# A change to a kernel

A Trainium2 kernel in Tile. Each change is traced through the code before it is run; then its result is given, and at the end why.

## The reference

~~~python
import jax, jax.numpy as jnp
from jax import lax
import numpy as np
D_MODEL = 2048
BATCH = 1
SEQ = 512
DEPTH = 1
CHUNK = 64
HEAD_DIM = 128
N_HEADS_SB = 8
N_HEADS_FOX = 8
W_SB = N_HEADS_SB * HEAD_DIM
W_FOX = N_HEADS_FOX * HEAD_DIM
MIX_WIDTH = W_SB + W_FOX
IN_COLS = 3 * W_SB + 3 * W_FOX + N_HEADS_FOX
D_FF = 4 * D_MODEL
Q_BLOCK = 128
EPS = 1e-6
kernel_name = "hybrid_stickbreaking_fox_block"
def rmsnorm(x, g):
    xf = x.astype(jnp.float32)
    var = jnp.mean(xf * xf, axis=-1, keepdims=True)
    return (xf * lax.rsqrt(var + EPS) * g.astype(jnp.float32)).astype(x.dtype)
def head_rmsnorm(o, g):
    of = o.astype(jnp.float32)
    of = of * lax.rsqrt(jnp.mean(of * of, axis=-1, keepdims=True) + EPS)
    b, h, s, d = o.shape
    of = jnp.transpose(of, (0, 2, 1, 3)).reshape(b, s, h * d)
    return (of * g.astype(jnp.float32)).astype(o.dtype)
def split_heads(t, n_heads):
    b, s, _ = t.shape
    return jnp.transpose(t.reshape(b, s, n_heads, HEAD_DIM), (0, 2, 1, 3))
def stick_breaking_attention(q, k, v):
    seq = q.shape[2]
    scale = HEAD_DIM ** -0.5
    outs = []
    for i in range(seq // Q_BLOCK):
        end = (i + 1) * Q_BLOCK
        qb = q[:, :, i * Q_BLOCK:end]
        kb = k[:, :, :end]
        vb = v[:, :, :end]
        z = jnp.einsum('bhqd,bhkd->bhqk', qb, kb).astype(jnp.float32) * scale
        t_pos = i * Q_BLOCK + jnp.arange(Q_BLOCK)
        s_pos = jnp.arange(end)
        causal = s_pos[None, :] < t_pos[:, None]
        log_beta = jax.nn.log_sigmoid(z)
        log_keep = jnp.where(causal, jax.nn.log_sigmoid(-z), 0.0)
        rest = lax.cumsum(log_keep, axis=3, reverse=True) - log_keep
        a = jnp.where(causal, jnp.exp(log_beta + rest), 0.0)
        outs.append(jnp.einsum('bhqk,bhkd->bhqd', a.astype(v.dtype), vb))
    return jnp.concatenate(outs, axis=2)
def forgetting_attention(q, k, v, log_f):
    seq = q.shape[2]
    scale = HEAD_DIM ** -0.5
    c = lax.cumsum(log_f.astype(jnp.float32), axis=2)
    outs = []
    for i in range(seq // Q_BLOCK):
        end = (i + 1) * Q_BLOCK
        qb = q[:, :, i * Q_BLOCK:end]
        kb = k[:, :, :end]
        vb = v[:, :, :end]
        z = jnp.einsum('bhqd,bhkd->bhqk', qb, kb).astype(jnp.float32) * scale
        z = z + c[:, :, i * Q_BLOCK:end, None] - c[:, :, None, :end]
        t_pos = i * Q_BLOCK + jnp.arange(Q_BLOCK)
        s_pos = jnp.arange(end)
        causal = s_pos[None, :] <= t_pos[:, None]
        p = jax.nn.softmax(jnp.where(causal, z, -jnp.inf), axis=-1)
        outs.append(jnp.einsum('bhqk,bhkd->bhqd', p.astype(v.dtype), vb))
    return jnp.concatenate(outs, axis=2)
def setup_inputs(seed: int = 0) -> dict:
    key = jax.random.key(seed)
    ks = jax.random.split(key, 12)
    f32 = jnp.float32
    x = jax.random.normal(ks[0], (BATCH, SEQ, D_MODEL), f32)
    g_attn = 1.0 + 0.05 * jax.random.normal(ks[1], (DEPTH, D_MODEL), f32)
    w_in = jax.random.normal(ks[2], (DEPTH, D_MODEL, IN_COLS), f32) * D_MODEL ** -0.5
    b_f = jax.random.uniform(ks[3], (DEPTH, N_HEADS_FOX), f32, 1.0, 4.0)
    g_out_sb = 1.0 + 0.05 * jax.random.normal(ks[4], (DEPTH, W_SB), f32)
    g_out_fox = 1.0 + 0.05 * jax.random.normal(ks[5], (DEPTH, W_FOX), f32)
    w_out = jax.random.normal(ks[6], (DEPTH, MIX_WIDTH, D_MODEL), f32) * MIX_WIDTH ** -0.5
    g_mlp = 1.0 + 0.05 * jax.random.normal(ks[7], (DEPTH, D_MODEL), f32)
    w_up = jax.random.normal(ks[8], (DEPTH, D_MODEL, D_FF), f32) * D_MODEL ** -0.5
    w_down = jax.random.normal(ks[9], (DEPTH, D_FF, D_MODEL), f32) * D_FF ** -0.5
    g_final = 1.0 + 0.05 * jax.random.normal(ks[10], (D_MODEL,), f32)
    return {"x": x, "g_attn": g_attn, "w_in": w_in, "b_f": b_f,
            "g_out_sb": g_out_sb, "g_out_fox": g_out_fox, "w_out": w_out,
            "g_mlp": g_mlp, "w_up": w_up, "w_down": w_down, "g_final": g_final}
def reference(x, g_attn, w_in, b_f, g_out_sb, g_out_fox, w_out, g_mlp, w_up, w_down, g_final):
    o0 = 3 * W_SB
    o1 = o0 + 3 * W_FOX
    for l in range(DEPTH):
        h = rmsnorm(x, g_attn[l])
        proj = jnp.einsum('bsd,de->bse', h, w_in[l])
        qa = split_heads(proj[..., 0:W_SB], N_HEADS_SB)
        ka = split_heads(proj[..., W_SB:2 * W_SB], N_HEADS_SB)
        va = split_heads(proj[..., 2 * W_SB:o0], N_HEADS_SB)
        qf = split_heads(proj[..., o0:o0 + W_FOX], N_HEADS_FOX)
        kf = split_heads(proj[..., o0 + W_FOX:o0 + 2 * W_FOX], N_HEADS_FOX)
        vf = split_heads(proj[..., o0 + 2 * W_FOX:o1], N_HEADS_FOX)
        f_logit = proj[..., o1:].astype(jnp.float32) + b_f[l].astype(jnp.float32)
        log_f = jnp.transpose(jax.nn.log_sigmoid(f_logit), (0, 2, 1))
        o_sb = stick_breaking_attention(qa, ka, va)
        o_fox = forgetting_attention(qf, kf, vf, log_f)
        mixed = jnp.concatenate([head_rmsnorm(o_sb, g_out_sb[l]),
                                 head_rmsnorm(o_fox, g_out_fox[l])], axis=-1)
        x = x + jnp.einsum('bse,ed->bsd', mixed, w_out[l])
        h2 = rmsnorm(x, g_mlp[l])
        u = jax.nn.relu(jnp.einsum('bsd,df->bsf', h2, w_up[l]))
        x = x + jnp.einsum('bsf,fd->bsd', u * u, w_down[l])
    return rmsnorm(x, g_final)
_drawn_inputs = setup_inputs
def setup_inputs(seed=0):
    import zlib
    import numpy as np
    out = dict(_drawn_inputs(seed))
    spreads = {}
    factors = {}
    for name, (base, spread) in spreads.items():
        noise = np.random.default_rng([zlib.crc32(name.encode()), seed]).standard_normal(out[name].shape)
        drawn = base * np.exp(spread * noise) if base else spread * noise
        out[name] = __import__('jax').numpy.asarray(drawn.astype(out[name].dtype))
    for name, factor in factors.items():
        out[name] = (out[name] * factor).astype(out[name].dtype)
    return out
~~~

## The kernel

This version passes the check below. Parts that the changes do not touch are left out, as marked.

~~~python
from contextlib import ExitStack
import concourse.bass as bass
import concourse.tile as tile
from concourse import mybir
from concourse._compat import with_exitstack
from concourse.masks import make_identity
F32 = mybir.dt.float32
F32R = mybir.dt.float32r
AF = mybir.ActivationFunctionType
ALU = mybir.AluOpType
PSUM = bass.MemoryType.PSUM
P = 128
NT = 512
TB = NT // P
D = 2048
KC = D // P
NH = 8
DFF = 4 * D
EPS = 1e-6
SCALE = P ** -0.5
NEG = -1.0e30
WSB = NH * P
O1 = 6 * WSB
NU = DFF // P // 2
OFF_Q = [896, 1024, 512, 0]
OFF_T = [0, 512, 1024, 896]
@with_exitstack
def block_kernel(ctx, tc, x, g_attn, w_in, b_f, g_out_sb, g_out_fox, w_out, g_mlp, w_up, w_down, g_final, y):
    nc = tc.nc
    pe, act, dve, pool, sp = nc.tensor, nc.scalar, nc.vector, nc.gpsimd, nc.sync
# ... lines 31 to 33 left out
    cp = ctx.enter_context(tc.tile_pool(name="const", bufs=1))
    wp = ctx.enter_context(tc.tile_pool(name="w", bufs=3))
    cp.tile([P, 96], F32, name="pad0")
    pad = ctx.enter_context(tc.tile_pool(name="pad", bufs=1, side="right"))
    pad.tile([P, 120], F32, name="pad2")
    up_cm = tc.tile_pool(name="u", bufs=1, side="right")
    up = up_cm.__enter__()
    dp = ctx.enter_context(tc.tile_pool(name="dp", bufs=1, space=bass.MemoryType.DRAM))
    acc_cm = tc.tile_pool(name="acc", bufs=4, space=PSUM)
    acc = acc_cm.__enter__()
    lows = [None]
    def split(hi, lo, src, scale=None):
        if scale is None:
            ins = act.copy(hi, src)
            lows[0] = dve.tensor_tensor(lo, src, hi.bitcast(F32), op=ALU.subtract)
        else:
            ins = act.mul(hi, src, scale)
            dve.scalar_tensor_tensor(lo, src, scale, hi.bitcast(F32), op0=ALU.mult, op1=ALU.subtract)
        return ins
    def hi_lo(n):
        return [wp.tile([P, 2 * NT], F32R, tag=f"w{c}", name=f"w{c}")[:, :n] for c in "hl"]
    def load_w(src, a, b):
        raw = wp.tile([P, a, b], F32, tag="wraw", name="wraw")
        src = src if isinstance(src, list) else [src]
        for i, r in enumerate(src):
            n = b // len(src)
            sp.dma_start(raw[:, :, i * n:(i + 1) * n], r)
        out = []
        per = min(a, 2 * NT // b)
        for i in range(0, a, per):
            hi, lo = (w.rearrange("p (a b) -> p a b", a=per) for w in hi_lo(per * b))
            split(hi, lo, raw[:, i:i + per, :])
            out += [(hi[:, j, :], lo[:, j, :]) for j in range(per)]
        return out
    def mm3(out, sh, sl, mh, ml, first, last):
        pe.matmul(out, sh, mh, start=first, stop=False, skip_group_check=True)
        pe.matmul(out, sh, ml, start=False, stop=False, skip_group_check=True)
        pe.matmul(out, sl, mh, start=False, stop=last, skip_group_check=True)
    def rsqrt(out, v, a, b):
        act.activation(a, v, AF.Ln)
        act.activation(a, a, AF.Exp, scale=-0.5)
        dve.scalar_tensor_tensor(b, a, -0.5, v, op0=ALU.mult, op1=ALU.mult)
        dve.tensor_tensor(b, b, a, op=ALU.mult)
        dve.scalar_tensor_tensor(out, b, 1.5, a, op0=ALU.add, op1=ALU.mult)
    def row_rstd(ss, name):
        v = cp.tile([P, TB], F32, name=name + "v")
        dve.tensor_reduce(v, ss, axis=mybir.AxisListType.X, op=ALU.add)
        dve.tensor_scalar(v, v, 1.0 / D, EPS, op0=ALU.mult, op1=ALU.add)
        a = cp.tile([P, TB], F32, name=name + "a")
        b = cp.tile([P, TB], F32, name=name + "b")
        rsqrt(v, v, a, b)
        return v
    def along_free(trp, r, wide):
        for t in range(TB):
            dve.tensor_copy(wide[:, t * P:(t + 1) * P], r[:, t:t + 1].to_broadcast([P, P]))
        ps = trp.tile([P, NT], F32, tag="tr", name="trb")
        for t in range(TB):
            pe.transpose(ps[:, t * P:(t + 1) * P], wide[:, t * P:(t + 1) * P], ident)
        return ps
    def u_tile(c):
        return tuple(up.tile([P, NT], F32R, tag=f"u{p}{c}", name=f"u{p}") for p in "hl")
    ident = cp.tile([P, P], F32, name="ident")
    make_identity(nc, ident)
    g_rows = cp.tile([KC, P], F32, name="g_rows")
    act.dma_start(g_rows, g_attn[0].rearrange("(h p) -> h p", p=P))
    act.preload_act_table_set("natural_log_exp_and_others")
    g_in = cp.tile([P, KC], F32, name="g_in")
    g_rest = cp.tile([P, KC + 2 * NH], F32, name="g_rest")
    g_up, g_sb, g_fx = g_rest[:, :KC], g_rest[:, KC:KC + NH], g_rest[:, KC + NH:]
    bf = cp.tile([P, NH], F32, name="bf")
    cp.tile([P, 16], F32, name="pad1")
    ss1 = cp.tile([P, TB, 4], F32, name="ss1")[:, :, :2]
    ss2 = cp.tile([P, TB, 4], F32, name="ss2")
    ss3 = cp.tile([P, TB, 4], F32, name="ss3")
    mixp_cm = tc.tile_pool(name="mix", bufs=1, side="right")
    mixp = mixp_cm.__enter__()
    mixed = mixp.tile([P, 2 * NH, NT], F32, name="mixed")
    with (
        tc.tile_pool(name="hp", bufs=1) as hp,
        tc.tile_pool(name="att", bufs=1, side="right") as at,
    ):
        utri = at.tile([P, P], F32R, name="utri")
        onesr = at.tile([P, P], F32R, name="onesr")
        hH = hp.tile([P, KC, NT], F32R, name="hH")
        hL = hp.tile([P, KC, NT], F32R, name="hL")
        xq = x.rearrange("(t p) c -> p t c", p=P)
        def transpose_x(k, trp):
            c, i = divmod(k, 4)
            ps = trp.tile([P, NT], F32, tag="tr", name="tr")
            for t in range(TB):
                pe.transpose(ps[:, t * P:(t + 1) * P], mixed[:, 4 * c + t, i * P:(i + 1) * P], ident)
            return split(hH[:, k, :], hL[:, k, :], ps, g_in[:, k:k + 1])
        def accumulate_v(c0, m, steps, prepare=None, more=None):
            per = NT // m
            banks = [acc.tile([P, NT], F32, tag="acc", name="accv") for _ in range(2 if more is not None else TB // per)]
            if more is not None:
                banks += [more.tile([P, NT], F32, tag="more", name="accm") for _ in range(2)]
# ... lines 131 to 144 left out
        def take_v(ps, pairs=1):
            vs = [tuple(at.tile([P, TB, 2 * P], F32R, tag=f"v{c}", name=f"v{c}", bufs=3) for c in "hl") for _ in range(pairs)]
            for t in range(TB):
                for i, (vh, vl) in enumerate(vs):
                    split(vh[:, t, :], vl[:, t, :], ps[t][:, i * 2 * P:(i + 1) * 2 * P], r1[:, t:t + 1])
            return vs
        def project_q(c0, c, rb):
            ps = acc.tile([P, NT], F32, tag="acc", name="accq")
# ... lines 153 to 158 left out
            f = at.tile([P, NT], F32, tag="uh4", name="qf")
# ... lines 160 to 163 left out
        def wide(name, dt=F32):
            return at.tile([P, 1280], dt, tag=name, name=name)
        def scores(q, k):
            s = atp.tile([P, 1536], F32, tag="s", name="s")
            for i in (3, 2, 0, 1):
                n = (i + 1) * P
                qs = slice(i * P, (i + 1) * P)
                mm3(s[:, OFF_Q[i]:OFF_Q[i] + n], q[0][:, qs], q[1][:, qs], k[0][:, :n], k[1][:, :n], i != 0, True)
            return s[:, :1280]
        def rows(w):
            return [w[:, OFF_Q[i]:OFF_Q[i] + (i + 1) * P] for i in range(TB)]
        def causal(w, op, fill):
            for d, n in ((w[:, P:1280].rearrange("p (a b) -> p a b", b=384)[:, :, 256:], 3), (w[:, 896:1024], 1)):
                pool.affine_select(out=d, in_=d, compare_op=op, fill=fill, base=0,
                                   pattern=[[0, n], [-1, P]] if n > 1 else [[-1, P]], channel_multiplier=1)
        def weigh(h, v, hc, w, gv, left=2):
            pt = atp.tile([P, 1536], F32, tag="s", name="pt")
# ... lines 181 to 187 left out
            if left == 0:
                oq = atp.tile([P, 1536], F32, tag="s", name="oq")
                o, q = oq[:, :NT], oq[:, NT:2 * NT]
            else:
                o, q = atp.tile([P, NT], F32, tag="o", name="o"), None
# ... lines 193 to 196 left out
            if left == 0:
                os_, ra = (at.tile([P, NT], F32, name=f"{c}_last") for c in ("os", "ra"))
            else:
                os_ = at.tile([P, NT], F32, tag="ul4", name="os")
                ra = at.tile([P, NT], F32, tag="uh5", name="ra")
            if left == 1:
                n1 = at.tile([P, 2 * NT], F32, tag="vh", name="n1", bufs=3)
                n2 = at.tile([P, 2 * NT], F32R, tag="vl", name="n2", bufs=3)
# ... lines 205 to 211 left out
            if q is None:
                q = atp.tile([P, NT], F32, tag="o", name="ssq")
# ... lines 214 to 232 left out
        def attend_fox(h, v, hc, q, k):
            ck = atp.tile([P, NT], F32, tag="o", name="ck")
            pe.matmul(ck, nsel[:, h, :], ckT, start=True, stop=True)
            cb = at.tile([P, NT], F32, tag="ul5", name="cb")
# ... lines 237 to 242 left out
            ml = at.tile([P, P], F32, tag="ml", name="ml")
# ... lines 244 to 255 left out
        def v_columns(h):
            return 2 * WSB + h * P if h < NH else o0 + 2 * WSB + (h - NH) * P
        with tc.tile_pool(name="tr0", bufs=2, space=PSUM) as trp:
            def columns(out, v, n):
                ps = trp.tile([P, NT], F32, tag="tr", name="trg")
                pe.transpose(ps[:, :n], v, ident[:n, :n])
                dve.tensor_copy(out, ps[:, :n])
            def column_vectors(out, *rows):
                n = sum(r.shape[0] for r in rows)
                v = at.tile([n, P], F32, tag="rows", name="rows")
                i = 0
                for r in rows:
                    act.dma_start(v[i:i + r.shape[0], :], r)
                    i += r.shape[0]
                columns(out, v, n)
            X_AT = {0: 1, 1: 1, 2: 2, 4: 2, 6: 2, 8: 4, 12: 4}
# ... lines 272 to 290 left out
            psr = along_free(trp, r1, at.tile([P, NT], F32, tag="uh4", name="rw"))
            rb = at.tile([P, NT], F32, name="rb")
            rbq = at.tile([P, NT], F32, name="rbq")
            act.copy(rb, psr)
            act.mul(rbq, psr, SCALE)
            s = at.tile([P, P], F32, tag="uh5", name="tri")
# ... lines 297 to 299 left out
            one = at.tile([P, P], F32, tag="ul5", name="one")
            pool.memset(one, 1.0)
            dve.tensor_copy(onesr, one)
            nsel = at.tile([2 * NH, NH, P], F32R, name="nsel")
# ... lines 304 to 309 left out
        with tc.tile_pool(name="attp", bufs=1, space=PSUM) as atp:
            fl = at.tile([P, TB, NH], F32, name="fl")
            chl = at.tile([P, TB, 2 * NH], F32, name="chl")
            cr = at.tile([P, TB, NH], F32R, name="cr")
            cq = at.tile([P, TB, NH], F32, name="cq")
            lf = at.tile([P, TB, 2 * NH], F32R, name="lf")
            fe = at.tile([P, TB, NH], F32, name="fe")
# ... lines 317 to 324 left out
            cps = atp.tile([P, TB, 2 * NH], F32, tag="o", name="cps")
# ... lines 326 to 334 left out
            cT = atp.tile([2 * NH, NT], F32, tag="o", name="cT")
            for t in range(TB):
                pe.transpose(cT[:, t * P:(t + 1) * P], chl[:, t, :], ident)
            ckT = at.tile([2 * NH, NT], F32R, name="ckT")
            act.copy(ckT, cT)
            for n in range(0, 2 * NH, 2):
                def project(i):
                    h = order[n + i]
                    e = (o0 if h >= NH else 0) + h % NH * P
                    return project_q(e, 2 * i, rbq), project_q(e + WSB, 2 * i + 1, rb)
                def attend(i, qk):
                    h = order[n + i]
                    with tc.high_priority():
                        (attend_fox if h >= NH else attend_sb)(h % NH, v, i, *qk)
# ... lines 349 to 357 left out
    form = ctx.enter_context(tc.tile_pool(name="form", bufs=1, reuse_waits="tile"))
    F = {p: tuple(form.tile([P, KC // 2, 2 * P], F32R, tag=f"f{c}{p}", name=f"f{c}{p}") for c in "hl") for p in range(1, 8)}
    xp_cm = tc.tile_pool(name="xp", bufs=1, reuse_waits="tile")
    xp = xp_cm.__enter__()
    trp_cm = tc.tile_pool(name="tr1", bufs=4, space=PSUM, reuse_waits="tile")
    trp = trp_cm.__enter__()
    xd = [dp.tile([P, TB, NT], F32, name=f"xd{n}") for n in range(4)]
    def a_form(p, c, out):
        a11, a21, a12, a22 = (c[:, :, i, j:j + 2 * P] for i in range(2) for j in (0, 2 * P))
        if p == 5:
            dve.tensor_tensor(a22, a21, a22, op=ALU.add)
        if p == 6:
            dve.tensor_tensor(a22, a22, a11, op=ALU.subtract)
        if p == 7:
            dve.tensor_tensor(a21, a11, a21, op=ALU.subtract)
        if p == 3:
            dve.tensor_tensor(a12, a12, a22, op=ALU.subtract)
        split(*out, {1: a11, 2: a12, 5: a22, 6: a22, 4: a22, 7: a21, 3: a12}[p])
    A_ORDER = (1, 4, 5, 6, 2, 7, 3)
    for n in range(4):
        ns = slice(n * NT, (n + 1) * NT)
        ps = [acc.tile([P, NT], F32, tag="acc", name="acco") for _ in range(TB)]
        x2 = xp.tile([P, TB, NT], F32, tag="x2", name="x2")
        for k0 in range(0, 2 * NH, 2):
# ... lines 382 to 389 left out
            for t in range(TB):
                ts = slice(t * P, (t + 1) * P)
                for i in range(2):
                    mm3(ps[t], ms[i][0][:, ts], ms[i][1][:, ts], *w[i], k0 + i == 0, k0 + i == 2 * NH - 1)
        for t in range(TB):
            dve.tensor_tensor(x2[:, t, :], x2[:, t, :], ps[t], op=ALU.add)
            junk = xp.tile([P, NT], F32, tag="junk", name="junk")
            act.activation(junk, x2[:, t, :], AF.Square, accum_out=ss2[:, t, n:n + 1])
        hr = xp.tile([P, 2, 2, NT], F32, tag="hr", name="hr")
        for i in range(4):
            tr = trp.tile([P, NT], F32, tag="tr", name="tr1")
            for t in range(TB):
                pe.transpose(tr[:, t * P:(t + 1) * P], x2[:, t, i * P:(i + 1) * P], ident)
            k = 4 * n + i
            act.mul(hr[:, i // 2, i % 2, :], tr, g_up[:, k:k + 1])
        sp.dma_start(xd[n], x2)
        for p in A_ORDER:
            a_form(p, hr, [f[:, 2 * n:2 * n + 2, :] for f in F[p]])
    mixp_cm.__exit__(None, None, None)
    up_cm.__exit__(None, None, None)
    xp_cm.__exit__(None, None, None)
    trp_cm.__exit__(None, None, None)
    acc_cm.__exit__(None, None, None)
    v2 = cp.tile([P, TB], F32, name="v2")
    dve.tensor_reduce(v2, ss2, axis=mybir.AxisListType.X, op=ALU.add)
    dve.tensor_scalar(v2, v2, 1.0 / D, EPS, op0=ALU.mult, op1=ALU.add)
    ev = cp.tile([P, TB], F32, name="ev")
    dve.scalar_tensor_tensor(ev, v2, EPS, v2, op0=ALU.mult, op1=ALU.mult)
    rw = ctx.enter_context(tc.tile_pool(name="rw", bufs=5, side="right", reuse_waits="tile"))
    sg_cm = tc.tile_pool(name="sg", bufs=2, reuse_waits="tile")
    sg = sg_cm.__enter__()
    ups_cm = tc.tile_pool(name="ups", bufs=1, space=PSUM, reuse_waits="tile")
    ups = ups_cm.__enter__()
    GROUPS = [(0, 2)] + [(u, 4) for u in range(2, NU - 2, 4)]
    ufd = {}
    for u0, n in GROUPS:
        t_ = {p: dp.tile([P, 2, n, 2 * P], F32, name=f"ufd{p}_{u0}") for p in range(1, 8)}
        for j in range(0, n, 2):
            ufd[u0 + j] = {p: t_[p][:, :, j:j + 2, :] for p in t_}
            ufd[u0, n] = t_
    usd = [dp.tile([P, 2, 2, NT], F32, name=f"usd{u}") for u in range(2)]
    class Unit:
        def __init__(self, u):
            self.u = u
            cols = slice(2 * u * P, 2 * (u + 1) * P)
            rows_ = w_up.rearrange("(a i p) f -> i p a f", i=2, p=P)
            if u == 0:
                self.b = [[wp.tile([P, KC // 2, P], F32, tag="wraw", name="wq") for _ in range(2)] for _ in range(1)]
                for j in range(2):
                    sp.dma_start(self.b[0][j], rows_[0][:, :, j * P:(j + 1) * P])
            else:
                self.b = []
            for i in range(len(self.b), 2):
                raw = rw.tile([P, KC // 2, 2 * P], F32, tag="rw", name="wu")
                sp.dma_start(raw, rows_[i][:, :, cols])
                self.b.append([raw[:, :, j * P:(j + 1) * P] for j in range(2)])
            self.A, self.B, self.C = (ups.tile([P, NT], F32, tag=c, name=f"ps{c}", bufs=n)[:, :2 * P]
                                      for c, n in (("a", 3), ("b", 2), ("c", 3)))
            if u % 2 == 0:
                hidden[0] = sg.tile([P, 2, 2, NT], F32, tag="c", name="c")
            self.pair = hidden[0]
            self.c = hidden[0][:, u % 2]
        def product(self, p):
            (b11, b12), (b21, b22) = self.b
            if p == 5:
                dve.tensor_tensor(b11, b12, b11, op=ALU.subtract)
            if p == 6:
                dve.tensor_tensor(b11, b22, b11, op=ALU.subtract)
            if p == 4:
                dve.tensor_tensor(b21, b21, b11, op=ALU.subtract)
            if p == 7:
                dve.tensor_tensor(b12, b22, b12, op=ALU.subtract)
            hi, lo = (w.rearrange("p (a b) -> p a b", b=P) for w in hi_lo(2 * NT))
            split(hi, lo, {1: b11, 2: b21, 5: b11, 6: b11, 4: b21, 7: b12, 3: b22}[p])
            ps = {1: self.A, 6: self.A, 7: self.A, 4: self.A, 2: self.B, 5: self.C, 3: self.C}[p]
            for a in range(KC // 2):
                mm3(ps, hi[:, a, :], lo[:, a, :], F[p][0][:, a, :], F[p][1][:, a, :], a == 0 and p in (1, 2, 5), a == KC // 2 - 1)
            t1, t2 = slice(0, 2 * P), slice(2 * P, NT)
            if p in (1, 6, 7):
                self.m = sg.tile([P, 2 * P], F32, tag=f"m{p}", name=f"s{p}")
                act.copy(self.m, self.A)
                if p == 6:
                    self.m6 = self.m
                if p == 1:
                    self.m1 = self.m
            if p == 7:
                dve.tensor_tensor(self.c[:, 1, t2], self.m, self.C, op=ALU.add)
            if p == 2:
                dve.tensor_tensor(self.c[:, 0, t1], self.m1, self.B, op=ALU.add)
            if p == 4:
                act.copy(self.c[:, 0, t2], self.A)
            if p == 3:
                dve.tensor_tensor(self.c[:, 1, t1], self.m6, self.C, op=ALU.add)
                act.activation(self.c, self.c, AF.Relu)
                act.activation(self.c, self.c, AF.Square)
    def store_form(p, c, dst):
        st = sg.tile([P, 2, 2, 2 * P], F32R, tag="st", name="st")
        a_form(p, c, (st[:, 0], st[:, 1]))
        sp.dma_start(dst, st.bitcast(F32))
    hidden = {}
    todo = []
    old = None
    for u in range(NU + 1):
        new = Unit(u) if u < NU else None
        for who, p in ((new, 1), (old, 4), (new, 5), (new, 6), (old, 3), (new, 2), (new, 7)):
            if who is None:
                continue
            who.product(p)
            if todo:
                store_form(*todo.pop(0))
            if p == 3 and who.u % 2 == 1 and who.u < NU - 2:
                todo += [(q, who.pair, ufd[who.u - 1][q]) for q in A_ORDER]
        old = new
    for u in range(2):
        for h in range(2):
            st = sg.tile([P, 2, NT], F32R, tag="st", name="su")
            split(st[:, 0], st[:, 1], hidden[0][:, u, h])
            sp.dma_start(usd[u][:, :, h, :], st.bitcast(F32))
    sg_cm.__exit__(None, None, None)
    ups_cm.__exit__(None, None, None)
    SUM_AT = {2: 1, 4: 5, 7: 6, 3: 2, 5: 7, 6: 4}
    UF_AT = {1: 1, 2: 5, 5: 6, 6: 2, 4: 7, 7: 4, 3: 3}
    ORDER = (1, 2, 5, 6, 4, 7, 3)
    QUADS = [[2, 3], [4, 7]]
    M = {p: form.tile([P, 2, 2, NT], F32, tag=f"fl{SUM_AT[p]}", name=f"m{p}") for p in SUM_AT}
    def x2(t, n):
        return M[QUADS[t // 2][n // 2]][:, t % 2, n % 2, :]
    sp_ = ctx.enter_context(tc.tile_pool(name="spare", bufs=1, reuse_waits="tile"))
    dps_cm = tc.tile_pool(name="dps", bufs=2, space=PSUM, reuse_waits="tile")
    dps = dps_cm.__enter__()
    mps_cm = tc.tile_pool(name="mps", bufs=1, space=PSUM, reuse_waits="tile")
    mps = mps_cm.__enter__()
    M1 = [mps.tile([P, 2, NT], F32, name=f"m1{db}") for db in range(2)]
    uf = {}
    def load_uf(p, group):
        uf[p] = form.tile([P, 2, group[1], 2 * P], F32R, tag=f"fh{UF_AT[p]}", name=f"uf{p}")
        sp.dma_start(uf[p].bitcast(F32), ufd[group][p])
    def load_b(group, db):
        u0, n = group
        rows_ = w_down[2 * u0 * P:2 * (u0 + n) * P].rearrange("(u s p) c -> s p u c", s=2, p=P)
        b = []
        for j in range(2):
            for s in range(2):
                t_ = rw.tile([P, n, NT], F32, tag="rw", name="wd")
                c0 = j * 2 * NT + db * NT
                sp.dma_start(t_, rows_[s][:, :, c0:c0 + NT])
                b.append(t_)
        return b
    def product(p, b, db, n, first):
        b11, b21, b12, b22 = b
        if p == 5:
            dve.tensor_tensor(b11, b12, b11, op=ALU.subtract)
        if p == 6:
            dve.tensor_tensor(b11, b22, b11, op=ALU.subtract)
        if p == 4:
            dve.tensor_tensor(b21, b21, b11, op=ALU.subtract)
        if p == 7:
            dve.tensor_tensor(b12, b22, b12, op=ALU.subtract)
        src = {1: b11, 2: b21, 5: b11, 6: b11, 4: b21, 7: b12, 3: b22}[p]
        ps = M1[db] if p == 1 else dps.tile([P, 2, NT], F32, tag="dps", name="accd")
        for u0 in range(0, n, 2):
            hi, lo = (w.rearrange("p (a b) -> p a b", a=2) for w in hi_lo(2 * NT))
            split(hi, lo, src[:, u0:u0 + 2, :])
            for t in range(2):
                ts = slice(t * P, (t + 1) * P)
                for u in range(2):
                    mm3(ps[:, t, :], uf[p][:, 0, u0 + u, ts], uf[p][:, 1, u0 + u, ts], hi[:, u, :], lo[:, u, :],
                        u0 + u == 0 and (first or p != 1), u0 + u == n - 1)
        if p == 1:
            return
        if first and p in (5, 6):
            act.copy(M[p][:, :, db, :], ps)
        else:
            dve.tensor_tensor(M[p][:, :, db, :], M[p][:, :, db, :], ps, op=ALU.add)
    for p in ORDER:
        load_uf(p, GROUPS[0])
    for p, t0, j in ((2, 0, 0), (4, 1, 0), (7, 1, 1), (3, 0, 1)):
        for db in range(2):
            sp.dma_start(M[p][:, :, db, :], xd[2 * j + db][:, 2 * t0:2 * t0 + 2, :])
        for t in range(2):
            act.mul(M[p][:, t], M[p][:, t], v2[:, 2 * t0 + t:2 * t0 + t + 1])
    dve.tensor_tensor(M[4], M[4], M[7], op=ALU.subtract)
    ws, us, late = {}, [None, None], []
    def last_weights(n, at_):
        raw = rw.tile([P, 4, NT], F32, tag="rw", name="wl")
        f = 2 * (NU - 2)
        sp.dma_start(raw, w_down[f * P:(f + 4) * P, n * NT:(n + 1) * NT].rearrange("(a p) c -> p a c", p=P))
        for u in range(2):
            t_ = at_[u]([P, 2, 2, NT], f"ws{n}_{u}")
            ws[n, u] = (t_[:, 0], t_[:, 1])
            split(t_[:, 0], t_[:, 1], raw[:, 2 * u:2 * u + 2, :])
    def in_form(p):
        return lambda shape, name: form.tile(shape, F32R, tag=f"fh{UF_AT[p]}", name=name)
    def in_spare(tag):
        return lambda shape, name: sp_.tile(shape, F32R, tag=tag, name=name)
    def last_hidden(u, at_):
        t_ = at_([P, 2, 2, NT], f"us{u}")
        sp.dma_start(t_.bitcast(F32), usd[u])
        us[u] = (t_[:, 0], t_[:, 1])
    for g, group in enumerate(GROUPS):
        for db in range(2):
            if g == len(GROUPS) - 1 and db == 1:
                last_hidden(0, in_spare("us0"))
                last_weights(0, [in_spare("ws0"), in_spare("ws1")])
            b = load_b(group, db)
            for p in ORDER:
                product(p, b, db, group[1], g == 0)
                if db == 1 and g < len(GROUPS) - 1:
                    load_uf(p, GROUPS[g + 1])
    last_low = lows[0]
    last_hidden(1, in_form(1))
    def closing(db, *sums):
        for o, a, b_ in sums:
            dve.tensor_tensor(*(M1[db] if i == 1 else M[i][:, :, db, :] for i in (o, a, b_)), op=ALU.add)
    def last_product(t, n, pool_, tag):
        ts = slice(t * P, (t + 1) * P)
        ps = pool_.tile([P, NT], F32, tag=tag, name="acce")
        for i in range(4):
            wh, wl = ws[n, i // 2]
            mm3(ps, *(h[:, i % 2, ts] for h in us[i // 2]), wh[:, i % 2, :], wl[:, i % 2, :], i == 0, i == 3)
        ins = dve.tensor_tensor(x2(t, n), x2(t, n), ps, op=ALU.add)
        junk = sp_.tile([P, NT], F32, tag="junk", name="junk3")
        act.activation(junk, x2(t, n), AF.Square, accum_out=ss3[:, t, n:n + 1])
        if (t, n) != (TB - 1, 3):
            pool.tensor_tensor(x2(t, n), x2(t, n), gf[:, n * NT:(n + 1) * NT], op=ALU.mult)
        return ins
    def last_row(t):
        v, a, b_ = (cp.tile([P, 1], F32, name=f"{c}3{t}") for c in "vab")
# ... lines 618 to 633 left out
        else:
# ... lines 635 to 637 left out
            dve.tensor_scalar(x2(t, 2), x2(t, 2), v, None, op0=ALU.mult)
            for n, q in ((0, sp), (3, act), (2, sp), (1, act)):
                q.dma_start(rows_[:, n * NT:(n + 1) * NT], x2(t, n))
    with tc.issue_after(last_low.ins):
        last_weights(1, [in_form(2), in_form(5)])
        for db in range(2):
            closing(db, (2, 2, 1), (6, 6, 1))
        for n in (2, 3):
            closing(n - 2, (3, 3, 6), (3, 3, 5))
            last_weights(n, [in_form(6), in_form(4)] if n == 2 else [in_form(7), in_form(3)])
    mps_cm.__exit__(None, None, None)
    dps_cm.__exit__(None, None, None)
    tps = ctx.enter_context(tc.tile_pool(name="tps", bufs=4, space=PSUM, reuse_waits="tile"))
    acc = ctx.enter_context(tc.tile_pool(name="acc2", bufs=4, space=PSUM, reuse_waits="tile"))
    gf = form.tile([P, D], F32, tag="fl3", name="gf")
# ... lines 653 to 657 left out
    for db in range(2):
# ... lines 659 to 666 left out
_INS = ["x", "g_attn", "w_in", "b_f", "g_out_sb", "g_out_fox", "w_out", "g_mlp", "w_up", "w_down", "g_final"]
_OUTS = [((1, 512, 2048), "float32")]
def kernel(**inputs):
# ... lines 670 to 676 left out
    for name in _INS:
        a = _np.ascontiguousarray(inputs[name])
        arrays[f"in_{name}_dram"] = a
        args.append(nc.dram_tensor(f"in_{name}_dram", a.shape, _mybir.dt.from_np(a.dtype), kind="ExternalInput").ap())
    for i, (shape, dtype) in enumerate(_OUTS):
        dt = _mybir.dt.from_np(_np.dtype(dtype))
        args.append(nc.dram_tensor(f"out_{i}_dram", shape, dt, kind="ExternalOutput").ap())
# ... lines 684 to 689 left out
~~~

## The check

Each version is built for the chip and then run in the instruction-level simulator with its race detector on. The run must end, and the outputs must be finite and agree with the reference within bounds. A version can fail by a data race, a semaphore race, a deadlock, NaN or inf, wrong values, a read of memory that it has not written, or a refusal by the build. The simulator fills memory that was never written with NaN and refuses most reads of bytes that still belong to an earlier tile. Tile gives a tile its slot at its first write; tiles of one tag take their slots in the order in which the code first writes them, while other ready work may be reordered; a deadlock over slots is found when the kernel is built.

## Change 1, to the kernel above

~~~diff
--- before.py
+++ after.py
@@ -50,7 +50,12 @@
             ins = act.mul(hi, src, scale)
             dve.scalar_tensor_tensor(lo, src, scale, hi.bitcast(F32), op0=ALU.mult, op1=ALU.subtract)
         return ins
+    more_parts, turn = [], [0]
     def hi_lo(n):
+        turn[0] += 1
+        i = turn[0] % (3 + len(more_parts))
+        if i >= 3:
+            return [w[:, :n] for w in more_parts[i - 3]()]
         return [wp.tile([P, 2 * NT], F32R, tag=f"w{c}", name=f"w{c}")[:, :n] for c in "hl"]
     def load_w(src, a, b):
         raw = wp.tile([P, a, b], F32, tag="wraw", name="wraw")
@@ -357,22 +362,24 @@
                     attend(i, qk[i])
     form = ctx.enter_context(tc.tile_pool(name="form", bufs=1, reuse_waits="tile"))
     F = {p: tuple(form.tile([P, KC // 2, 2 * P], F32R, tag=f"f{c}{p}", name=f"f{c}{p}") for c in "hl") for p in range(1, 8)}
+    sm = ctx.enter_context(tc.tile_pool(name="sm", bufs=2, reuse_waits="tile"))
     xp_cm = tc.tile_pool(name="xp", bufs=1, reuse_waits="tile")
     xp = xp_cm.__enter__()
     trp_cm = tc.tile_pool(name="tr1", bufs=4, space=PSUM, reuse_waits="tile")
     trp = trp_cm.__enter__()
     xd = [dp.tile([P, TB, NT], F32, name=f"xd{n}") for n in range(4)]
-    def a_form(p, c, out):
+    def a_form(p, c, out, s=None):
         a11, a21, a12, a22 = (c[:, :, i, j:j + 2 * P] for i in range(2) for j in (0, 2 * P))
+        s = a22 if s is None else s
         if p == 5:
-            dve.tensor_tensor(a22, a21, a22, op=ALU.add)
+            dve.tensor_tensor(s, a21, a22, op=ALU.add)
         if p == 6:
-            dve.tensor_tensor(a22, a22, a11, op=ALU.subtract)
+            dve.tensor_tensor(s, s, a11, op=ALU.subtract)
         if p == 7:
             dve.tensor_tensor(a21, a11, a21, op=ALU.subtract)
         if p == 3:
-            dve.tensor_tensor(a12, a12, a22, op=ALU.subtract)
-        split(*out, {1: a11, 2: a12, 5: a22, 6: a22, 4: a22, 7: a21, 3: a12}[p])
+            dve.tensor_tensor(a12, a12, s, op=ALU.subtract)
+        split(*out, {1: a11, 2: a12, 5: s, 6: s, 4: a22, 7: a21, 3: a12}[p])
     A_ORDER = (1, 4, 5, 6, 2, 7, 3)
     for n in range(4):
         ns = slice(n * NT, (n + 1) * NT)
@@ -393,8 +400,6 @@
                     mm3(ps[t], ms[i][0][:, ts], ms[i][1][:, ts], *w[i], k0 + i == 0, k0 + i == 2 * NH - 1)
         for t in range(TB):
             dve.tensor_tensor(x2[:, t, :], x2[:, t, :], ps[t], op=ALU.add)
-            junk = xp.tile([P, NT], F32, tag="junk", name="junk")
-            act.activation(junk, x2[:, t, :], AF.Square, accum_out=ss2[:, t, n:n + 1])
         hr = xp.tile([P, 2, 2, NT], F32, tag="hr", name="hr")
         for i in range(4):
             tr = trp.tile([P, NT], F32, tag="tr", name="tr1")
@@ -403,30 +408,30 @@
             k = 4 * n + i
             act.mul(hr[:, i // 2, i % 2, :], tr, g_up[:, k:k + 1])
         sp.dma_start(xd[n], x2)
-        for p in A_ORDER:
-            a_form(p, hr, [f[:, 2 * n:2 * n + 2, :] for f in F[p]])
+        s12 = xp.tile([P, 2, 2 * P], F32, tag="s12", name="s12")
+        for p in (1, 5, 6, 2, 7, 4, 3):
+            if n == 3 and p == 4:
+                break
+            a_form(p, hr, [f[:, 2 * n:2 * n + 2, :] for f in F[p]], s12)
+        for t in range(TB):
+            junk = xp.tile([P, NT], F32, tag="junk", name="junk")
+            act.activation(junk, x2[:, t, :], AF.Square, accum_out=ss2[:, t, n:n + 1])
     mixp_cm.__exit__(None, None, None)
     up_cm.__exit__(None, None, None)
-    xp_cm.__exit__(None, None, None)
     trp_cm.__exit__(None, None, None)
     acc_cm.__exit__(None, None, None)
-    v2 = cp.tile([P, TB], F32, name="v2")
-    dve.tensor_reduce(v2, ss2, axis=mybir.AxisListType.X, op=ALU.add)
-    dve.tensor_scalar(v2, v2, 1.0 / D, EPS, op0=ALU.mult, op1=ALU.add)
-    ev = cp.tile([P, TB], F32, name="ev")
-    dve.scalar_tensor_tensor(ev, v2, EPS, v2, op0=ALU.mult, op1=ALU.mult)
     rw = ctx.enter_context(tc.tile_pool(name="rw", bufs=5, side="right", reuse_waits="tile"))
-    sg_cm = tc.tile_pool(name="sg", bufs=2, reuse_waits="tile")
-    sg = sg_cm.__enter__()
-    ups_cm = tc.tile_pool(name="ups", bufs=1, space=PSUM, reuse_waits="tile")
+    ups_cm = tc.tile_pool(name="ups", bufs=2, space=PSUM, reuse_waits="tile")
     ups = ups_cm.__enter__()
-    GROUPS = [(0, 2)] + [(u, 4) for u in range(2, NU - 2, 4)]
-    ufd = {}
+    mps_cm = tc.tile_pool(name="mps", bufs=1, space=PSUM, side="right", reuse_waits="tile")
+    mps = mps_cm.__enter__()
+    M1 = [mps.tile([P, 2, NT], F32, name="m1_0")]
+    GROUPS = [(0, 3), (3, 3)] + [(u, 4) for u in range(6, NU - 2, 4)]
+    ufd, at_unit = {}, {}
     for u0, n in GROUPS:
-        t_ = {p: dp.tile([P, 2, n, 2 * P], F32, name=f"ufd{p}_{u0}") for p in range(1, 8)}
-        for j in range(0, n, 2):
-            ufd[u0 + j] = {p: t_[p][:, :, j:j + 2, :] for p in t_}
-            ufd[u0, n] = t_
+        ufd[u0, n] = {p: dp.tile([P, 2, n, 2 * P], F32, name=f"ufd{p}_{u0}") for p in range(1, 8)}
+        for j in range(n):
+            at_unit[u0 + j] = (u0, n), j
     usd = [dp.tile([P, 2, 2, NT], F32, name=f"usd{u}") for u in range(2)]
     class Unit:
         def __init__(self, u):
@@ -443,13 +448,13 @@
                 raw = rw.tile([P, KC // 2, 2 * P], F32, tag="rw", name="wu")
                 sp.dma_start(raw, rows_[i][:, :, cols])
                 self.b.append([raw[:, :, j * P:(j + 1) * P] for j in range(2)])
-            self.A, self.B, self.C = (ups.tile([P, NT], F32, tag=c, name=f"ps{c}", bufs=n)[:, :2 * P]
-                                      for c, n in (("a", 3), ("b", 2), ("c", 3)))
-            if u % 2 == 0:
-                hidden[0] = sg.tile([P, 2, 2, NT], F32, tag="c", name="c")
-            self.pair = hidden[0]
-            self.c = hidden[0][:, u % 2]
+            self.A, self.B, self.C = (ups.tile([P, NT], F32, tag=c, name=f"ps{c}")[:, :2 * P] for c in "abc")
         def product(self, p):
+            if p == 2:
+                if self.u % 2 == 0:
+                    hidden[0] = sg[0].tile([P, 2, 2, NT], F32, tag="c", name="c", bufs=2)
+                self.pair = hidden[0]
+                self.c = hidden[0][:, self.u % 2]
             (b11, b12), (b21, b22) = self.b
             if p == 5:
                 dve.tensor_tensor(b11, b12, b11, op=ALU.subtract)
@@ -466,7 +471,7 @@
                 mm3(ps, hi[:, a, :], lo[:, a, :], F[p][0][:, a, :], F[p][1][:, a, :], a == 0 and p in (1, 2, 5), a == KC // 2 - 1)
             t1, t2 = slice(0, 2 * P), slice(2 * P, NT)
             if p in (1, 6, 7):
-                self.m = sg.tile([P, 2 * P], F32, tag=f"m{p}", name=f"s{p}")
+                self.m = sm.tile([P, 2 * P], F32, tag="m6" if p == 6 else "m", name=f"s{p}", bufs=2 if p == 6 else 1)
                 act.copy(self.m, self.A)
                 if p == 6:
                     self.m6 = self.m
@@ -482,45 +487,26 @@
                 dve.tensor_tensor(self.c[:, 1, t1], self.m6, self.C, op=ALU.add)
                 act.activation(self.c, self.c, AF.Relu)
                 act.activation(self.c, self.c, AF.Square)
-    def store_form(p, c, dst):
-        st = sg.tile([P, 2, 2, 2 * P], F32R, tag="st", name="st")
+    def store_form(p, c, u):
+        st = wp.tile([P, 2, 2, 2 * P], F32R, tag="wraw", name="st")
         a_form(p, c, (st[:, 0], st[:, 1]))
-        sp.dma_start(dst, st.bitcast(F32))
-    hidden = {}
-    todo = []
-    old = None
-    for u in range(NU + 1):
-        new = Unit(u) if u < NU else None
-        for who, p in ((new, 1), (old, 4), (new, 5), (new, 6), (old, 3), (new, 2), (new, 7)):
-            if who is None:
-                continue
-            who.product(p)
-            if todo:
-                store_form(*todo.pop(0))
-            if p == 3 and who.u % 2 == 1 and who.u < NU - 2:
-                todo += [(q, who.pair, ufd[who.u - 1][q]) for q in A_ORDER]
-        old = new
-    for u in range(2):
-        for h in range(2):
-            st = sg.tile([P, 2, NT], F32R, tag="st", name="su")
-            split(st[:, 0], st[:, 1], hidden[0][:, u, h])
-            sp.dma_start(usd[u][:, :, h, :], st.bitcast(F32))
-    sg_cm.__exit__(None, None, None)
-    ups_cm.__exit__(None, None, None)
-    SUM_AT = {2: 1, 4: 5, 7: 6, 3: 2, 5: 7, 6: 4}
-    UF_AT = {1: 1, 2: 5, 5: 6, 6: 2, 4: 7, 7: 4, 3: 3}
-    ORDER = (1, 2, 5, 6, 4, 7, 3)
+        (g0, j0), (g1, j1) = (at_unit[u + i] for i in range(2))
+        if g0 == g1:
+            sp.dma_start(ufd[g0][p][:, :, j0:j0 + 2, :], st.bitcast(F32))
+        else:
+            for i, (g, j) in enumerate(((g0, j0), (g1, j1))):
+                sp.dma_start(ufd[g][p][:, :, j, :], st[:, :, i, :].bitcast(F32))
+    def store_last(u, h):
+        st = wp.tile([P, 2, NT], F32R, tag="wraw", name="su")
+        split(st[:, 0], st[:, 1], hidden[0][:, u, h])
+        sp.dma_start(usd[u][:, :, h, :], st.bitcast(F32))
+    ORDER = (1, 5, 2, 6, 3, 7, 4)
+    UF_AT = dict(zip(ORDER, (1, 5, 6, 2, 7, 4, 3)))
+    SUM_AT = dict(zip(ORDER[1:], (1, 5, 6, 2, 7, 4)))
     QUADS = [[2, 3], [4, 7]]
-    M = {p: form.tile([P, 2, 2, NT], F32, tag=f"fl{SUM_AT[p]}", name=f"m{p}") for p in SUM_AT}
+    M, uf = {}, {}
     def x2(t, n):
         return M[QUADS[t // 2][n // 2]][:, t % 2, n % 2, :]
-    sp_ = ctx.enter_context(tc.tile_pool(name="spare", bufs=1, reuse_waits="tile"))
-    dps_cm = tc.tile_pool(name="dps", bufs=2, space=PSUM, reuse_waits="tile")
-    dps = dps_cm.__enter__()
-    mps_cm = tc.tile_pool(name="mps", bufs=1, space=PSUM, reuse_waits="tile")
-    mps = mps_cm.__enter__()
-    M1 = [mps.tile([P, 2, NT], F32, name=f"m1{db}") for db in range(2)]
-    uf = {}
     def load_uf(p, group):
         uf[p] = form.tile([P, 2, group[1], 2 * P], F32R, tag=f"fh{UF_AT[p]}", name=f"uf{p}")
         sp.dma_start(uf[p].bitcast(F32), ufd[group][p])
@@ -528,15 +514,15 @@
         u0, n = group
         rows_ = w_down[2 * u0 * P:2 * (u0 + n) * P].rearrange("(u s p) c -> s p u c", s=2, p=P)
         b = []
-        for j in range(2):
-            for s in range(2):
+        for s in range(2):
+            for j in range(2):
                 t_ = rw.tile([P, n, NT], F32, tag="rw", name="wd")
                 c0 = j * 2 * NT + db * NT
                 sp.dma_start(t_, rows_[s][:, :, c0:c0 + NT])
                 b.append(t_)
         return b
-    def product(p, b, db, n, first):
-        b11, b21, b12, b22 = b
+    def second(p, b, db, n, first):
+        b11, b12, b21, b22 = b
         if p == 5:
             dve.tensor_tensor(b11, b12, b11, op=ALU.subtract)
         if p == 6:
@@ -548,28 +534,74 @@
         src = {1: b11, 2: b21, 5: b11, 6: b11, 4: b21, 7: b12, 3: b22}[p]
         ps = M1[db] if p == 1 else dps.tile([P, 2, NT], F32, tag="dps", name="accd")
         for u0 in range(0, n, 2):
-            hi, lo = (w.rearrange("p (a b) -> p a b", a=2) for w in hi_lo(2 * NT))
-            split(hi, lo, src[:, u0:u0 + 2, :])
+            m = min(2, n - u0)
+            hi, lo = (w.rearrange("p (a b) -> p a b", a=m) for w in hi_lo(m * NT))
+            split(hi, lo, src[:, u0:u0 + m, :])
             for t in range(2):
                 ts = slice(t * P, (t + 1) * P)
-                for u in range(2):
+                for u in range(m):
                     mm3(ps[:, t, :], uf[p][:, 0, u0 + u, ts], uf[p][:, 1, u0 + u, ts], hi[:, u, :], lo[:, u, :],
                         u0 + u == 0 and (first or p != 1), u0 + u == n - 1)
         if p == 1:
             return
-        if first and p in (5, 6):
+        if first:
+            if p not in M:
+                M[p] = form.tile([P, 2, 2, NT], F32, tag=f"fl{SUM_AT[p]}", name=f"m{p}")
             act.copy(M[p][:, :, db, :], ps)
         else:
             dve.tensor_tensor(M[p][:, :, db, :], M[p][:, :, db, :], ps, op=ALU.add)
-    for p in ORDER:
-        load_uf(p, GROUPS[0])
-    for p, t0, j in ((2, 0, 0), (4, 1, 0), (7, 1, 1), (3, 0, 1)):
-        for db in range(2):
-            sp.dma_start(M[p][:, :, db, :], xd[2 * j + db][:, 2 * t0:2 * t0 + 2, :])
+    def add_residual(p, db):
+        t0, j = {2: (0, 0), 3: (0, 1), 4: (1, 0), 7: (1, 1)}[p]
+        r = wp.tile([P, 2, NT], F32, tag="wraw", name="xr")
+        sp.dma_start(r, xd[2 * j + db][:, 2 * t0:2 * t0 + 2, :])
         for t in range(2):
-            act.mul(M[p][:, t], M[p][:, t], v2[:, 2 * t0 + t:2 * t0 + t + 1])
-    dve.tensor_tensor(M[4], M[4], M[7], op=ALU.subtract)
-    ws, us, late = {}, [None, None], []
+            act.mul(r[:, t], r[:, t], v2[:, 2 * t0 + t:2 * t0 + t + 1])
+        dve.tensor_tensor(M[p][:, :, db, :], M[p][:, :, db, :], r, op=ALU.add)
+        if p == 7:
+            dve.tensor_tensor(M[4][:, :, db, :], M[4][:, :, db, :], r, op=ALU.subtract)
+    v2 = cp.tile([P, TB], F32, name="v2")
+    dve.tensor_reduce(v2, ss2, axis=mybir.AxisListType.X, op=ALU.add)
+    dve.tensor_scalar(v2, v2, 1.0 / D, EPS, op0=ALU.mult, op1=ALU.add)
+    ev = cp.tile([P, TB], F32, name="ev")
+    dve.scalar_tensor_tensor(ev, v2, EPS, v2, op0=ALU.mult, op1=ALU.mult)
+    def parts_at(pool_, tag):
+        t_ = pool_.tile([P, 2, 2 * NT], F32R, tag=tag, name="wx")
+        return [t_[:, 0], t_[:, 1]]
+    hidden = {}
+    todo, sg = [], []
+    old = None
+    for u in range(NU + 1):
+        new = Unit(u) if u < NU else None
+        if u == NU - 1:
+            for p in ORDER:
+                load_uf(p, GROUPS[0])
+            b_first = load_b(GROUPS[0], 0)
+        if new is None:
+            second(1, b_first, 0, GROUPS[0][1], True)
+        for i, (who, p) in enumerate(((new, 1), (old, 4), (new, 5), (new, 6), (old, 3), (new, 2), (new, 7))):
+            if who is None:
+                continue
+            who.product(p)
+            if u == 0 and p == 6:
+                for q in (4, 3):
+                    a_form(q, hr, [f[:, 6:, :] for f in F[q]], s12)
+                xp_cm.__exit__(None, None, None)
+                hx = ctx.enter_context(tc.tile_pool(name="hx", bufs=1, reuse_waits="tile"))
+                more_parts.append(lambda: parts_at(hx, "hx"))
+                sg_cm = tc.tile_pool(name="sg", bufs=1, reuse_waits="tile")
+                sg.append(sg_cm.__enter__())
+            if todo and i in (0, 2, 4, 5):
+                store_form(*todo.pop(0))
+            if p == 3 and who.u % 2 == 1 and who.u < NU - 2:
+                todo += [(q, who.pair, who.u - 1) for q in A_ORDER]
+        old = new
+    ups_cm.__exit__(None, None, None)
+    mps2_cm = tc.tile_pool(name="mps2", bufs=1, space=PSUM, side="right", reuse_waits="tile")
+    M1.append(mps2_cm.__enter__().tile([P, 2, NT], F32, name="m1_1"))
+    dps_cm = tc.tile_pool(name="dps", bufs=2, space=PSUM, reuse_waits="tile")
+    dps = dps_cm.__enter__()
+    more_parts.append(lambda: parts_at(form, "fl3"))
+    ws, us = {}, [None, None]
     def last_weights(n, at_):
         raw = rw.tile([P, 4, NT], F32, tag="rw", name="wl")
         f = 2 * (NU - 2)
@@ -580,24 +612,38 @@
             split(t_[:, 0], t_[:, 1], raw[:, 2 * u:2 * u + 2, :])
     def in_form(p):
         return lambda shape, name: form.tile(shape, F32R, tag=f"fh{UF_AT[p]}", name=name)
-    def in_spare(tag):
-        return lambda shape, name: sp_.tile(shape, F32R, tag=tag, name=name)
-    def last_hidden(u, at_):
-        t_ = at_([P, 2, 2, NT], f"us{u}")
-        sp.dma_start(t_.bitcast(F32), usd[u])
-        us[u] = (t_[:, 0], t_[:, 1])
+    def last_hidden(u, *tiles):
+        us[u] = []
+        for i in range(2):
+            t_ = tiles[i]([P, 2, NT], f"us{u}_{i}")
+            sp.dma_start(t_.bitcast(F32), usd[u][:, :, i, :])
+            us[u].append((t_[:, 0], t_[:, 1]))
+    jobs = [lambda u=u, h=h: store_last(u, h) for u in range(2) for h in range(2)]
+    pieces = [(p, db) for db in range(2) for p in (2, 3, 7, 4)]
+    spare = None
     for g, group in enumerate(GROUPS):
+        last = g == len(GROUPS) - 1
         for db in range(2):
-            if g == len(GROUPS) - 1 and db == 1:
-                last_hidden(0, in_spare("us0"))
-                last_weights(0, [in_spare("ws0"), in_spare("ws1")])
-            b = load_b(group, db)
-            for p in ORDER:
-                product(p, b, db, group[1], g == 0)
-                if db == 1 and g < len(GROUPS) - 1:
+            if last and db == 1:
+                in_w = lambda shape, name: wp.tile(shape, F32R, tag="wraw", name=name)
+                last_hidden(0, in_w, in_w)
+                last_weights(0, [lambda shape, name, i=i: spare.tile(shape, F32R, name=name) for i in range(2)])
+            b = b_first if g + db == 0 else load_b(group, db)
+            for i, p in enumerate(ORDER):
+                if g + db + i:
+                    second(p, b, db, group[1], g == 0)
+                if db == 1 and not last:
                     load_uf(p, GROUPS[g + 1])
+                if g == 1 and jobs and i % 2 == 0:
+                    jobs.pop(0)()
+                if g > 1 and pieces and i == 2:
+                    add_residual(*pieces.pop(0))
+        if g == 1:
+            sg_cm.__exit__(None, None, None)
+            spare = ctx.enter_context(tc.tile_pool(name="spare", bufs=1, reuse_waits="tile"))
     last_low = lows[0]
-    last_hidden(1, in_form(1))
+    both = form.tile([P, 2, 2, NT], F32R, tag=f"fh{UF_AT[1]}", name="us1")
+    last_hidden(1, *(lambda shape, name, i=i: both[:, i] for i in range(2)))
     def closing(db, *sums):
         for o, a, b_ in sums:
             dve.tensor_tensor(*(M1[db] if i == 1 else M[i][:, :, db, :] for i in (o, a, b_)), op=ALU.add)
@@ -606,9 +652,9 @@
         ps = pool_.tile([P, NT], F32, tag=tag, name="acce")
         for i in range(4):
             wh, wl = ws[n, i // 2]
-            mm3(ps, *(h[:, i % 2, ts] for h in us[i // 2]), wh[:, i % 2, :], wl[:, i % 2, :], i == 0, i == 3)
+            mm3(ps, *(h[:, ts] for h in us[i // 2][i % 2]), wh[:, i % 2, :], wl[:, i % 2, :], i == 0, i == 3)
         ins = dve.tensor_tensor(x2(t, n), x2(t, n), ps, op=ALU.add)
-        junk = sp_.tile([P, NT], F32, tag="junk", name="junk3")
+        junk = spare.tile([P, NT], F32, tag="junk", name="junk3")
         act.activation(junk, x2(t, n), AF.Square, accum_out=ss3[:, t, n:n + 1])
         if (t, n) != (TB - 1, 3):
             pool.tensor_tensor(x2(t, n), x2(t, n), gf[:, n * NT:(n + 1) * NT], op=ALU.mult)
@@ -639,14 +685,15 @@
             for n, q in ((0, sp), (3, act), (2, sp), (1, act)):
                 q.dma_start(rows_[:, n * NT:(n + 1) * NT], x2(t, n))
     with tc.issue_after(last_low.ins):
-        last_weights(1, [in_form(2), in_form(5)])
+        last_weights(1, [in_form(5), in_form(2)])
         for db in range(2):
             closing(db, (2, 2, 1), (6, 6, 1))
         for n in (2, 3):
             closing(n - 2, (3, 3, 6), (3, 3, 5))
-            last_weights(n, [in_form(6), in_form(4)] if n == 2 else [in_form(7), in_form(3)])
+            last_weights(n, [in_form(6), in_form(3)] if n == 2 else [in_form(7), in_form(4)])
+    dps_cm.__exit__(None, None, None)
+    mps2_cm.__exit__(None, None, None)
     mps_cm.__exit__(None, None, None)
-    dps_cm.__exit__(None, None, None)
     tps = ctx.enter_context(tc.tile_pool(name="tps", bufs=4, space=PSUM, reuse_waits="tile"))
     acc = ctx.enter_context(tc.tile_pool(name="acc2", bufs=4, space=PSUM, reuse_waits="tile"))
     gf = form.tile([P, D], F32, tag="fl3", name="gf")
~~~

### Trace

**Step 1: the diff in order.**
- `hi_lo` gains `more_parts` and `turn`, so calls rotate over tag `wh`/`wl` and extra tiles.
- Pool `sm` is added (tags `m`, `m6`). `a_form` takes an optional scratch `s`.
- The xd loop moves the squares later, adds `s12` (2 KiB), changes the order, and for n = 3 stops before p = 4.
- v2/ev move below. PSUM becomes `ups` with bufs=2 plus `mps` on the right, and `M1` starts with one tile.
- GROUPS becomes 3, 3, then fours. `at_unit` maps a unit to (group, j).
- `Unit` takes `hidden` at p = 2. `store_form` uses tag `wraw` and at_unit. The final hidden stores become jobs.
- ORDER, UF_AT, SUM_AT and the order of `load_b` change. `second` creates M lazily, and `add_residual` is new.
- The unit loop prefetches uf and b, runs `second(1, ...)` early, opens `hx` and `sg`, and pops `todo` only at some i.
- The last weights and hidden tiles move to `wraw`, `spare` and new form tags.

**Step 2: `a_form` with `s12`.** Does p = 4 still see the original a22? In order 1, 5, 6, 2, 7, 4, 3, p = 5 writes s = a21 + a22 and p = 6 writes s - a11. a22 is never written, so p = 4 splits the original. p = 7 changes a21 after p = 5 has read it. p = 3 takes a12 - s. Shapes are [P, 2, 256] on both sides. For n = 3, forms 4 and 3 are written inside u = 0 after product 6, into `f[:, 6:, :]`. F[4] and F[3] are first read by `(old, 4)` and `(old, 3)` at u = 1. `store_form` passes no s, and A_ORDER puts 4 before 5, so in-place use is right there too.

**Step 3: `sg` and `hx` opening.** Is `sg[0]` filled before its first use? It is appended at u = 0, p == 6. The first use is p == 2, which follows in the same trip. xp closes after the deferred forms, its last readers.

**Step 4: PSUM.** ups has 3 tags × 2 = 6 banks, and m1_0 has 2, total 8. After ups closes, m1_0 2 + m1_1 2 + dps 2 × 2 = 8. `second(1, b_first, 0, ...)` needs only `M1[0]`, which exists. Accumulator A keeps 1, 6, 7, 4 of one unit in its own bank, and C keeps 5 and 3.

**Step 5: prefetch.** At u = 31, `load_uf` is written before `product(1)` of unit 31, which still reads F[1]. Does it clobber or deadlock? The first write to the tag waits for the release of the F tile, which depends on all its readers. No unit product reads uf. `second(1)` comes at u = 32 and needs fh1, whose last F reader is at u = 31. The rw tag holds 5 slots: with unit 30 finished, unit 31 holds 2 and three b tiles fit. `second(1)` reads only b11, the first. The fourth waits for unit 31, which depends on none of them. No cycle.

**Step 6: second-product algebra.** `load_b` now yields s outer, j inner: b11, b12, b21, b22, matching the unpacking. In order 1, 5, 2, 6, 3, 7, 4, p = 2 reads b21 before p = 4 changes it, and p = 4 reads b11 after p = 6. For n = 3, u0 = 2 gives m = 1, n = 512 columns, and stop falls at u = 2. M is copied for both db in g = 0 and added to later. SUM_AT leaves `fl3` free for the extra parts.

**Step 7: residual.** `pieces` has 8 entries. g = 2..7 with two db each gives 12 turns, so all are used. M[4] gets its own term minus that of 7, as before. v2 is written before the loop.

**Step 8: the `todo` queue.** Are all forms stored? NU = 8192/128/2 = 32. Each odd `who.u` < 30 pushes 7 entries at `p == 3`, which is i = 4, after that trip's pop. Pops happen at `i in (0, 2, 4, 5)`, and only where who is not None, since `continue` comes first.

First push: u = 2, i = 4 (who.u = 1). Pops: u = 2 i = 5 (1); u = 3 i = 0, 2, 4, 5 (5); u = 4 i = 0, 2 (7). The queue is empty before the push at u = 4, i = 4. The same pattern holds in a middle trip: push at u = 16, emptied at u = 18, i = 2.

Last push: u = 30, i = 4, who.u = 29. Pops: u = 30 i = 5 (1); u = 31 i = 0, 2, 4, 5 (5). At u = 32, `new` is None, so i = 0, 2, 3, 5, 6 are skipped. i = 1 is `(old, 4)`, which is not in the set. i = 4 is `(old, 3)` and pops one (6). One entry of seven remains.

**Step 9: which entry, and is it drained elsewhere?** A_ORDER is (1, 4, 5, 6, 2, 7, 3), so the remaining entry is q = 3 with u = 28. `at_unit[28]` is ((26, 4), 2) and `at_unit[29]` is ((26, 4), 3). So `ufd[26, 4][3][:, :, 2:4, :]` is not written. After the loop the code uses `jobs` and `pieces`, and never `todo`. The jobs store only `usd`. No other printed line writes ufd.

**Step 10: the reader.** GROUPS ends with (26, 4), since range(6, 30, 4) ends at 26. In g = 6, db = 1, `load_uf(3, GROUPS[7])` copies the whole `ufd[26, 4][3]`, half of it never written. `second(3, ...)` then multiplies u0 + u = 2, 3 from it into dps, and the sum is added to M[3], an output quadrant. With NaN fill, those values are NaN.

**Step 11: remaining places.** The c tag has 2 slots; pair k is stored by u = 2k + 4, i = 2 and pair k + 2 is first written at i = 5, so no deadlock. `last_hidden(0, in_w, in_w)` holds two of three wraw slots, and no residual or job comes later. Space in the second phase: rw 40 + form 112 + w 36 (if wraw is 4 KiB) + sm 3 + hx 8 + sg 16 = 215 KiB, against 40 + 112 + 36 + 30 = 218 in the passing code; with spare (18) it is 217. In the xd phase growth is 5 KiB (sm 3, s12 2), and the number of `up` tiles is not printed, so that total cannot be formed. Lines of prepare, weigh, accumulate_v, attend_fox, attend_sb, project_q, last_row and kernel are left out and do not touch `todo` in print.

**Step 12: weighing.** The dropped seventh store is independent of schedule: the queue is filled and popped when the program is traced. No build fault was found ahead of it. The forecast is a read of DRAM never written, in the load of `uf[3]` for the last group. NaN in M[3] would be its consequence, so the main uncertainty is whether it is named by the read or by the NaN.

Verdict before the run: it reads memory that it has not written, or goes out of bounds (chance of passing: 3 in 100).

### Result

The version produced NaN or inf.

~~~text
NonfiniteError: ufd3_26_6634 has 131072 nan elements, 50%
~~~

## Trying a fix

Steps 8 to 10 found this fault. In `ufd3_26_6634`, the 3 is form `p`, and the 26 is group (26, 4)'s first unit. The tile has 128 × 2 × 4 × 256 = 262144 elements, so 131072 NaN elements are its unwritten slots 2:4.

~~~diff
--- before.py
+++ after.py
@@ -591,5 +591,5 @@
                 sg_cm = tc.tile_pool(name="sg", bufs=1, reuse_waits="tile")
                 sg.append(sg_cm.__enter__())
-            if todo and i in (0, 2, 4, 5):
+            if todo and (new is None or i in (0, 2, 4, 5)):
                 store_form(*todo.pop(0))
             if p == 3 and who.u % 2 == 1 and who.u < NU - 2:
~~~

Two entries enter u = 32, for forms 7 and 3. Product 4 now pops the first and product 3 the second, so the queue ends empty and slots 2:4 are stored before `load_uf` reads them. The pair is still held by its `c` slot, and `wraw` gains one ordinary short-lived tile, with no new space. Total space is unchanged. The remaining risk is a fault after the last group's load that the NaN hid. Chance of passing: 88 in 100.

The patched version passed the check.

The run confirms that the queue's last entry is stored before its reader, and the check found no second fault behind the NaN; the patched version was not run on a chip. The patch cures the fault. It gives up only the change's spacing of pops in the last trip, where `(old, 4)` now pops too. Draining `todo` after the loop, while `sg` is still open, would be another place.

## Why change 1 failed

A queue filled and popped while the program is traced stores only what is popped, whatever the schedule; this comes from the code, and the check's NaN fill exposes it.

Before the change every product with a unit popped: two of the last seven entries left after i = 5 and 6 of u = 30, and the first five of the seven products of u = 31 took the other five.

A chip would load whatever DRAM held there, and `second(3, ...)` would add its products into M[3], an output quadrant, so results would be wrong (not run).

The trace in hindsight. The cause was reached by the right route: step 8 counted pushes and pops, and steps 9 and 10 followed the leftover entry to its tensor and reader. The patched version's pass bears these steps out.

Step 12 left open whether the read or the NaN would be named. The message reports nan elements in the stored tensor itself, which settles that doubt: the verdict and step 12's forecast named the wrong kind of failure, a read of unwritten memory, though the fault behind it was the right one.

The first result shows that the build was accepted, so the space total that step 11 could not form, and the slot orders of steps 5 and 11, did not stop it. Step 11 set the left-out lines aside.

To carry over. When a change thins the points at which a work queue is popped, count pushes against pops through the final trip, where skipped iterations remove pops, and look for a line that drains the remainder before its reader.
